# A change to a kernel

A Trainium2 kernel in Tile. Each change is traced through the code before it is run; then its result is given, and at the end why.

## The inputs

From the reference program:

~~~python
D_MODEL = 1024
BATCH = 1
SEQ = 1024
DEPTH = 2
ROPE_THETA = 10000.0
QBLOCK = 128
NORM_EPS = 1e-6
NEG_INF = -1e30
MLA_HEADS = 8
MLA_Q_LORA = 384
MLA_KV_LORA = 256
MLA_NOPE = 64
MLA_ROPE = 32
MLA_V = 64
SWA_HEADS = 8
SWA_KV_HEADS = 2
SWA_HD = 64
SWA_WINDOW = 128
DIFF_HEADS = 4
DIFF_HD = 64
FOX_HEADS = 8
FOX_HD = 64
FORGET_BIAS_MEAN = 3.0
EVEN_WIDTH = MLA_HEADS * MLA_V + SWA_HEADS * SWA_HD
ODD_WIDTH = DIFF_HEADS * 2 * DIFF_HD + FOX_HEADS * FOX_HD
EVEN_SPLITS = [MLA_Q_LORA, MLA_KV_LORA, MLA_ROPE, SWA_HEADS * SWA_HD,
               SWA_KV_HEADS * SWA_HD, SWA_KV_HEADS * SWA_HD, EVEN_WIDTH]
ODD_SPLITS = [DIFF_HEADS * 2 * DIFF_HD, DIFF_HEADS * 2 * DIFF_HD, DIFF_HEADS * 2 * DIFF_HD,
              FOX_HEADS * FOX_HD, FOX_HEADS * FOX_HD, FOX_HEADS * FOX_HD, FOX_HEADS, ODD_WIDTH]
EVEN_IN = sum(EVEN_SPLITS)
ODD_IN = sum(ODD_SPLITS)
kernel_name = 'hybrid_mla_swa_diff_fox_block'
_drawn_inputs = setup_inputs
def setup_inputs(seed: int = 0) -> dict:
    key = jax.random.key(seed)
    ks = jax.random.split(key, 20)
    n_even = (DEPTH + 1) // 2
    n_odd = DEPTH // 2
    def nrm(k, shape, std):
        return std * jax.random.normal(k, shape, jnp.float32)
    return {
        'x': nrm(ks[0], (BATCH, SEQ, D_MODEL), 1.0),
        'c': nrm(ks[1], (BATCH, D_MODEL), 1.0),
        'w_ada': nrm(ks[2], (DEPTH, D_MODEL, 3 * D_MODEL), 0.5 * D_MODEL ** -0.5),
        'b_ada': nrm(ks[3], (DEPTH, 3 * D_MODEL), 0.01),
        'g_pre': 1.0 + nrm(ks[4], (DEPTH, D_MODEL), 0.02),
        'g_post': 1.0 + nrm(ks[5], (DEPTH, D_MODEL), 0.02),
        'ev_w_in': nrm(ks[6], (n_even, D_MODEL, EVEN_IN), D_MODEL ** -0.5),
        'ev_q_norm': 1.0 + nrm(ks[7], (n_even, MLA_Q_LORA), 0.02),
        'ev_kv_norm': 1.0 + nrm(ks[8], (n_even, MLA_KV_LORA), 0.02),
        'ev_w_uq': nrm(ks[9], (n_even, MLA_Q_LORA, MLA_HEADS * (MLA_NOPE + MLA_ROPE)), MLA_Q_LORA ** -0.5),
        'ev_w_ukv': nrm(ks[10], (n_even, MLA_KV_LORA, MLA_HEADS * (MLA_NOPE + MLA_V)), MLA_KV_LORA ** -0.5),
        'ev_sinks': nrm(ks[11], (n_even, SWA_HEADS), 0.5),
        'ev_w_out': nrm(ks[12], (n_even, EVEN_WIDTH, D_MODEL), EVEN_WIDTH ** -0.5),
        'od_w_in': nrm(ks[13], (n_odd, D_MODEL, ODD_IN), D_MODEL ** -0.5),
        'od_forget_bias': FORGET_BIAS_MEAN + nrm(ks[14], (n_odd, FOX_HEADS), 0.5),
        'od_lambda': nrm(ks[15], (n_odd, 4, DIFF_HD), 0.1),
        'od_subln': 1.0 + nrm(ks[16], (n_odd, 2 * DIFF_HD), 0.02),
        'od_w_out': nrm(ks[17], (n_odd, ODD_WIDTH, D_MODEL), ODD_WIDTH ** -0.5),
    }
def setup_inputs(seed=0):
    import zlib
    import numpy as np
    out = dict(_drawn_inputs(seed))
    spreads = {}
    factors = {'b_ada': 3.006,
     'g_pre': 5.278,
     'g_post': 6.526,
     'ev_q_norm': 8.0,
     'ev_kv_norm': 8.0,
     'ev_sinks': 8.0,
     'od_subln': 8.0}
    for name, (base, spread) in spreads.items():
        noise = np.random.default_rng([zlib.crc32(name.encode()), seed]).standard_normal(out[name].shape)
        drawn = base * np.exp(spread * noise) if base else spread * noise
        out[name] = __import__('jax').numpy.asarray(drawn.astype(out[name].dtype))
    for name, factor in factors.items():
        out[name] = (out[name] * factor).astype(out[name].dtype)
    return out
~~~

## The kernel

This version passes the check below. Parts that the changes do not touch are left out, as marked.

~~~python
import math
from contextlib import ExitStack
import numpy as np
import concourse.bass as bass
import concourse.tile as tile
from concourse import mybir
from concourse._compat import with_exitstack
F32 = mybir.dt.float32
F32R = mybir.dt.float32r
BF16 = mybir.dt.bfloat16
AF = mybir.ActivationFunctionType
ALU = mybir.AluOpType
# ... lines 13 to 15 left out
BIG = 3.0e38
EPS = 1e-6
C = 512
LAM_INIT = 0.8 - 0.6 * math.exp(-0.3 * 1)
# ... lines 20 to 26 stand in the diff
        self.sb = ctx.enter_context(tc.tile_pool(name="sb", bufs=1))
        self.ps = ctx.enter_context(tc.tile_pool(name="ps", bufs=1, space=PSUM))
        self.dr = ctx.enter_context(tc.tile_pool(name="dr", bufs=1, space=DRAM))
        self.sb2 = None
# ... lines 31 to 33 left out
        self.ogd = d("ogd", [2, 8, 2, 128, C])
        self.gd = d("gd", [8, 2, 128, C])
        self.qd = d("qd", [4, 128, 1024])
        self.qrd = d("qrd", [2, 128, 1024])
        self.kd = d("kd", [4, 128, 1024])
        self.krd = d("krd", [32, 1024])
# ... lines 40 to 45 stand in the diff
        return pool.tile(shape, dt, name=f"{tag}_{self.n}", tag=tag, bufs=bufs or self.BUFS[tag])
    def tmp(self):
        return self.t("t", [128, C])
    def hl(self, tag):
        return self.t(tag, [128, C], F32R), self.t(tag, [128, C], F32R)
    def const(self, name, shape, dt=F32):
        return self.sb.tile(shape, dt, name=name, tag=name, bufs=1)
    PS = dict(S=2, pt=1, pj=2, o=1)
# ... lines 54 to 61 stand in the diff
        (lo_eng or nc.vector).tensor_tensor(out=lo, in0=src, in1=hi.bitcast(F32), op=ALU.subtract)
    def weight(self, ap, nk, m=128):
        nc = self.nc
        raw = self.t("wr", [128, 8, 128])
        hi = self.t("wh", [128, 8, 128], F32R)
        lo = self.t("wl", [128, 8, 128], F32R)
# ... lines 68 to 78 stand in the diff
                nxt = load(jobs[n + 1])
            for k0, nk, src, use in parts:
                both = self.psum("S") if dense else None
                for i, ch in enumerate(src):
                    p = both[:m, i * C:i * C + C] if dense else self.psum("pj")[:m]
                    for kc in range(nk):
                        sh, sl = src[ch][kc]
                        k = k0 + kc
                        nc.tensor.matmul(p, wh[:, k, :m], sh, start=(kc == 0), stop=False)
# ... lines 88 to 94 stand in the diff
        for x in tiles:
            s = self.tmp()
            nc.scalar.activation(s, x, AF.Square)
            if a is None:
                a = s
# ... lines 100 to 110 stand in the diff
        nc.scalar.activation(r, r, AF.Exp, scale=-0.5)
        nc.vector.tensor_tensor(out=w, in0=v, in1=r, op=ALU.mult)
        nc.vector.tensor_tensor(out=w, in0=w, in1=r, op=ALU.mult)
        nc.vector.tensor_scalar(w, w, -0.5, 1.5, op0=ALU.mult, op1=ALU.add)
        nc.vector.tensor_tensor(out=r, in0=r, in1=w, op=ALU.mult)
        return r
    def setup(self):
        nc, I = self.nc, self.I
# ... lines 119 to 126 left out
        nc.scalar.activation(th, self.v_c, AF.Tanh, scale=0.5)
# ... lines 128 to 131 left out
    def setup2(self):
        nc, I = self.nc, self.I
# ... lines 134 to 137 left out
        self.mask = self.const("mask", [128, 1024], BF16)
        nc.vector.memset(self.mask[:, :896], 0.0)
        nc.vector.tensor_copy(self.mask[:, 896:], tri[:, 128:256])
        self.smask = self.const("smask", [128, 256], BF16)
# ... lines 142 to 144 left out
        self.nsink = self.const("nsink", [128, 8])
# ... lines 146 to 148 left out
        l2 = self.t("sm8", [128, 8], bufs=1, pool=self.sb)
        for i in range(2):
# ... lines 151 to 153 left out
            nc.vector.tensor_reduce(out=l2[:, i:i + 1], in_=pr, axis=mybir.AxisListType.X, op=ALU.add)
        nc.scalar.activation(l2[:, 0:2], l2[:, 0:2], AF.Exp)
        self.nlam = self.const("nlam", [128, 1])
# ... lines 157 to 163 stand in the diff
        nc.sync.dma_start(self.rs, I["rs"])
    def ada(self, l, lo, hi, acc, raw):
        nc = self.nc
        n = (hi - lo) * 128
        a = acc()[:, :n]
        for kc in range(8):
# ... lines 170 to 182 left out
        for e in range(lo, hi, 4):
            m = self.mod[l][:, e:e + 4]
            if e // 8 == 1:
                nc.vector.scalar_tensor_tensor(out=m, in0=m, scalar=1.0, in1=self.v_gpre[:, l * 8 + e - 8:l * 8 + e - 4],
# ... lines 187 to 193 stand in the diff
            yield from self.ada(l, lo, lo + 4, slot, slot)
    def pre_norm(self, l, xs, r):
        nc = self.nc
        h = []
        for kc, x in enumerate(xs):
# ... lines 199 to 206 left out
    def rope(self, p, ch):
        nc = self.nc
        cs = slice(ch * C, ch * C + C)
# ... lines 210 to 217 left out
        return z
    def gate(self, p, dst):
        nc = self.nc
# ... lines 221 to 235 stand in the diff
        return pt
    def v_split(self, src, ch, V, heads, eng):
        nc = self.nc
        src = src.rearrange("p (b h d) -> p b h d", b=4, h=heads)
        hi = V[:, ch * 4:ch * 4 + 4, :, 0, :]
# ... lines 241 to 249 stand in the diff
        k0, k1 = keys
        o = 0
        while k0 < k1:
# ... lines 253 to 256 left out
            dst = S[:, o:o + w]
# ... lines 258 to 262 left out
            k0 = e
# ... lines 264 to 266 left out
    def soft(self, S, n, add, scale, init=BIG):
        nc = self.nc
        nm, l = self.small(), self.small()
        nc.vector.tensor_tensor_reduce(out=S[:, :n], in0=S[:, :n], in1=add, scale=-scale, scalar=init,
                                       op0=ALU.add, op1=ALU.min, accum_out=nm)
        P = self.t("p", [128, 1024])
        nc.scalar.activation(P[:, :n], S[:, :n], AF.Exp, bias=nm, scale=-1.0, accum_out=l)
        return P, l, nm
    def normalise(self, P, l, n):
        nc = self.nc
        r = self.small()
        nc.vector.reciprocal(r, l)
        nc.vector.tensor_scalar(P[:, :n], P[:, :n], r, None, op0=ALU.mult)
    def turn(self, blocks):
        nc = self.nc
        pt = self.psum("pt")
        for n, b in enumerate(blocks):
            nc.tensor.transpose(pt[:, n * 128:n * 128 + 128], b, self.ident)
        w = 128 * len(blocks)
        hi, lo = self.t("pt_h", [128, C], F32R), self.t("pt_l", [128, C], F32R)
        self.split(hi[:, :w], lo[:, :w], pt[:, :w])
        return hi, lo
    def pv64(self, o, V, h, kb, hi, lo, cols, qcols, start, stop):
        nc = self.nc
        w = V[:, kb, h].rearrange("p a d -> p (a d)")
        nc.tensor.matmul(o[:, qcols], w, hi[:, cols], start=start, stop=False)
        nc.tensor.matmul(o[:, qcols], w, lo[:, cols], start=False, stop=stop)
    def pv128(self, o, V, h, kb, hi, lo, cols, qcols, start, stop):
        nc = self.nc
# ... lines 296 to 353 stand in the diff
            z = self.tmp()
            self.nc.sync.dma_start(z, self.vd[n, ch])
            self.v_split(z, ch, V, 2, self.nc.gpsimd)
# ... lines 357 to 387 stand in the diff
        def qrope(w):
# ... lines 389 to 395 stand in the diff
                    t0, t1 = self.tmp(), self.tmp()
                    nc.vector.tensor_tensor(out=t0, in0=za, in1=ms[:, cs], op=ALU.mult)
                    nc.gpsimd.tensor_tensor(out=t1, in0=zb, in1=ms[:, cs], op=ALU.mult)
                    nc.vector.tensor_tensor(out=za, in0=za, in1=mc[:, cs], op=ALU.mult)
                    nc.gpsimd.tensor_tensor(out=zb, in0=zb, in1=mc[:, cs], op=ALU.mult)
                    nc.vector.tensor_tensor(out=za, in0=za, in1=t1, op=ALU.subtract)
                    nc.vector.tensor_tensor(out=zb, in0=zb, in1=t0, op=ALU.add)
# ... lines 403 to 425 stand in the diff
            g = self.tmp()
# ... lines 427 to 488 stand in the diff
        diff = u < 4
        heads = 1 if diff else 2
# ... lines 491 to 494 left out
        def qk(name):
            def use(ch, p):
                hi, lo = self.hl("qk")
                tiles(name)[ch] = (hi, lo)
                self.split(hi, lo, self.rope(p, ch) if diff else p)
            return use
# ... lines 501 to 507 stand in the diff
            tiles("g")[ch] = t
        e = u % 4
# ... lines 510 to 550 stand in the diff
        state = {}
        def use(ch, p):
            z, a, f = self.tmp()[:8], self.tmp()[:8], self.tmp()[:8]
# ... lines 554 to 560 left out
            nc.vector.tensor_tensor_scan(f, a, z, 0.0 if ch == 0 else last, op0=ALU.mult, op1=ALU.add)
            if ch == 0:
                nc.vector.tensor_copy(last, f[:, C - 1:C])
# ... lines 564 to 587 stand in the diff
        for u in range(8):
            raw = self.tmp()
# ... lines 590 to 593 left out
        acc = self.t("qk", [128, C])
        def use(_, p):
            y = self.t("qk", [128, C])
# ... lines 597 to 603 stand in the diff
        yield from self.project([(self.I["wout"][l, ft], 8, 128, [(0, 8, {ch: src}, use)]) for ft in range(8)], dense)
        self.acc = acc
# ... lines 606 to 614 left out
    @staticmethod
    def drain(g):
# ... lines 617 to 641 stand in the diff
        for c in a:
            yield c
            n += 1
            if n % every == 0:
                next(b, None)
    def run(self):
        nc, I = self.nc, self.I
# ... lines 649 to 651 left out
        with self.tc.tile_pool(name="early", bufs=1) as early:
            rs, xs = [], []
# ... lines 654 to 660 left out
            raw = lambda: self.t("raw", [128, 2048], bufs=5, pool=early)
            acc = lambda: self.t("acc", [128, 2048], bufs=1, pool=early)
            load_x(0)
            self.drain(self.ada(0, 0, 16, acc, raw))
# ... lines 665 to 667 left out
            rs.append(self.rstd(self.square_sum(xs[1], nc.gpsimd), 1024))
            h.append(self.pre_norm(0, xs[1], rs[1]))
# ... lines 670 to 677 stand in the diff
                dst[ch] = (hi, lo)
# ... lines 679 to 713 stand in the diff
        to_odd(1)
        units = [self.odd_unit(u, h) for u in range(8)]
        units[3][0].append(lambda chs: self.forget_sums(h))
# ... lines 717 to 731 stand in the diff
        self.drain(second)
        self.residual(1, ys[1], self.x1d, self.out)
# ... lines 734 to 755 left out
    fb = np.zeros((128, 1), f)
# ... lines 757 to 786 left out
    out["rs"] = np.tile(np.concatenate([-s.T, s.T]), (2, 1)).astype(f)
    c, s = _rope(32)
    out["mc"] = np.tile(c.T, (8, 1)).astype(f)
    out["ms"] = np.tile(s.T, (8, 1)).astype(f)
    out["mk"] = np.tile(np.concatenate([-s.T, s.T]), (4, 1)).astype(f)
# ... lines 792 to 811 left out
~~~

## The check

Each version is built for the chip and then run in the instruction-level simulator with its race detector on. The run must end, and the outputs must be finite and agree with the reference within bounds. A version can fail by a data race, a semaphore race, a deadlock, NaN or inf, wrong values, a read of memory that it has not written, or a refusal by the build. The simulator fills memory that was never written with NaN and refuses most reads of bytes that still belong to an earlier tile. Tile gives a tile its slot at its first write; tiles of one tag take their slots in the order in which the code first writes them, while other ready work may be reordered; a deadlock over slots is found when the kernel is built. The race detector takes semaphore waits and drains, with what follows from them, as order. Queue order serves between TensorE's matmuls and transposes, except in the row-tile case below; on another engine it does not order a compute instruction's write after an earlier compute instruction's read, whatever the distance. It also counts as data races, when nothing orders them, two engines on one PSUM bank and 32-partition quadrant, reads included; two matmuls from different row tiles of one tiling mode into one bank and quadrant; and two Pool instructions in which different Q7 cores both read or both write the same 16 partitions, the cores being counted from each operand's start partition. A wait on an engine's compute instruction covers its earlier compute instructions. Most reads of SBUF or PSUM bytes last written under another tensor's name are refused, padding included.

## Change 1, to the kernel above

~~~diff
--- before.py
+++ after.py
@@ -20,7 +20,7 @@
 SC64 = 64 ** -0.5
 SC96 = 96 ** -0.5
 class Trunk:
-    BUFS = dict(h=32, wr=2, wh=2, wl=2, qk=24, ad=2, v=2, p=3, pt_h=2, pt_l=2, g=4, t=6, x8=3, sm=24, oe=1)
+    BUFS = dict(h=32, wr=2, wh=2, wl=2, qk=20, ad=2, v=2, p=5, pt_h=2, pt_l=2, g=4, t=8, x8=2, sm=24, oe=2)
     def __init__(self, ctx, tc, I, out):
         self.tc, self.nc, self.I, self.out = tc, tc.nc, I, out
         self.ctx = ctx
@@ -40,6 +40,7 @@
         self.vd = d("vd", [5, 2, 128, C])
         self.fd = d("fd", [8, 1024])
     EARLY = ("h", "wr", "wh", "wl", "t", "x8", "sm", "ad")
+    PE = mybir.EngineType.PE
     def t(self, tag, shape, dt=F32, bufs=None, pool=None):
         self.n += 1
         pool = pool or (self.sb if tag in self.EARLY else self.sb2)
@@ -54,8 +55,8 @@
     def psum(self, tag):
         self.n += 1
         return self.ps.tile([128, 1024 if tag == "S" else C], F32, name=f"{tag}_{self.n}", tag=tag, bufs=self.PS[tag])
-    def small(self):
-        return self.t("sm", [128, 1])
+    def small(self, n=1):
+        return self.t("sm", [128, 4])[:, :n]
     def split(self, hi, lo, src, lo_eng=None):
         nc = self.nc
         nc.scalar.activation(hi, src, AF.Copy)
@@ -68,11 +69,12 @@
         nc.sync.dma_start(raw[:, :nk, :m], ap)
         self.split(hi[:, :nk, :m], lo[:, :nk, :m], raw[:, :nk, :m], nc.gpsimd)
         return hi, lo
-    def project(self, jobs, dense=False):
+    def project(self, jobs, dense=False, mark=None):
         nc = self.nc
         jobs = list(jobs)
         load = lambda j: self.weight(j[0], j[1], j[2])
         nxt = load(jobs[0])
+        late = []
         for n, (_, _, m, parts) in enumerate(jobs):
             wh, wl = nxt
             if n + 1 < len(jobs):
@@ -88,7 +90,15 @@
                         nc.tensor.matmul(p, wh[:, k, :m], sl, start=False, stop=False)
                         nc.tensor.matmul(p, wl[:, k, :m], sh, start=False, stop=(kc == nk - 1))
                         yield 0.65
-                    use(ch, p)
+                        if kc == 1 and late:
+                            late.pop(0)()
+                    f = use(ch, p)
+                    if f:
+                        late.append(f)
+            if mark and mark(n):
+                yield mark(n)
+        for f in late:
+            f()
     def square_sum(self, tiles, eng):
         nc = self.nc
         a = None
@@ -100,11 +110,12 @@
             else:
                 eng.tensor_tensor(out=a, in0=a, in1=s, op=ALU.add)
         return a
-    def rstd(self, sq, n):
-        nc = self.nc
-        p = self.psum("pj")
+    def rstd(self, sq, n, r=None):
+        nc = self.nc
+        p = self.psum("pt")
         nc.tensor.matmul(p, self.ones, sq, start=True, stop=True)
-        v, r = self.tmp(), self.tmp()
+        v = self.tmp()
+        r = self.tmp() if r is None else r
         w = sq
         nc.vector.tensor_scalar(v, p, 1.0 / n, EPS, op0=ALU.mult, op1=ALU.add)
         nc.scalar.activation(r, v, AF.Ln)
@@ -157,7 +168,7 @@
         nc.vector.scalar_tensor_tensor(out=self.nlam, in0=l2[:, 1:2], scalar=-LAM_INIT, in1=l2[:, 0:1],
                                        op0=ALU.add, op1=ALU.subtract)
         self.subl = self.const("subl", [128, 1])
-        nc.vector.tensor_scalar(self.subl, self.v_subln, 0.5 * (1.0 - LAM_INIT), None, op0=ALU.mult)
+        nc.vector.tensor_scalar(self.subl, self.v_subln, 1.0 - LAM_INIT, None, op0=ALU.mult)
         self.rc = self.const("rc", [128, 1024])
         self.rs = self.const("rs", [128, 1024])
         nc.sync.dma_start(self.rc, I["rc"])
@@ -187,7 +198,7 @@
                                                op0=ALU.add, op1=ALU.mult)
             elif e // 8 == 2:
                 g = self.v_gpost[:, l * 8 + e - 16:l * 8 + e - 12]
-                nc.vector.tensor_tensor(out=m, in0=m, in1=g, op=ALU.mult)
+                nc.vector.scalar_tensor_tensor(out=m, in0=m, scalar=0.5, in1=g, op0=ALU.mult, op1=ALU.mult)
     def ada_behind(self):
         slot = lambda: self.t("ad", [128, C])
         for l, lo in [(0, 16), (0, 20)] + [(1, 4 * i) for i in range(6)]:
@@ -221,15 +232,16 @@
         th = self.tmp()
         nc.scalar.activation(th, p, AF.Tanh, scale=0.5)
         nc.vector.scalar_tensor_tensor(out=dst, in0=th, scalar=1.0, in1=p, op0=ALU.add, op1=ALU.mult)
-    def spill(self, src, *dsts):
+    def spill(self, src, dst):
         z = self.tmp()
         self.nc.scalar.activation(z, src, AF.Copy)
-        for rows, d in dsts:
-            self.nc.sync.dma_start(d, z[rows])
-    def turned(self, p):
-        nc = self.nc
+        self.nc.sync.dma_start(dst, z)
+    def copied(self, p):
         z = self.tmp()
-        nc.scalar.activation(z, p, AF.Copy)
+        self.nc.scalar.activation(z, p, AF.Copy)
+        return z
+    def turn_tokens(self, z):
+        nc = self.nc
         pt = self.psum("pt")
         for i in range(4):
             nc.tensor.transpose(pt[:, i * 128:i * 128 + 128], z[:, i * 128:i * 128 + 128], self.ident)
@@ -241,9 +253,9 @@
         lo = V[:, ch * 4:ch * 4 + 4, :, 1, :]
         for h in range(heads):
             self.split(hi[:, :, h], lo[:, :, h], src[:, :, h], eng)
-    def scores(self, qs, ks, i, keys, causal=False):
-        nc = self.nc
-        S = self.psum("S")
+    def scores(self, qs, ks, i, keys, causal=False, S=None):
+        nc = self.nc
+        S = self.psum("S") if S is None else S
         qh, ql = qs[i // 4]
         b = (i % 4) * 128
         qh, ql = qh[:, b:b + 128], ql[:, b:b + 128]
@@ -296,58 +308,100 @@
         nc.tensor.matmul(o[:, qcols], V[:, kb, 0, 0], hi[:, cols], start=start, stop=False)
         nc.tensor.matmul(o[:, qcols], V[:, kb, 0, 0], lo[:, cols], start=False, stop=False)
         nc.tensor.matmul(o[:, qcols], V[:, kb, 0, 1], hi[:, cols], start=False, stop=stop)
-    def causal_pair(self, j, Ps, o, pv, V, h):
-        for g in range(j + 1):
-            k0, k1 = 2 * g, 2 * g + 1
-            blk = lambda i, k: Ps[i][:, k * 128:k * 128 + 128]
-            last = g == j
-            bl = [blk(0, k0), blk(1, k0)] + ([] if last else [blk(0, k1)]) + [blk(1, k1)]
-            hi, lo = self.turn(bl)
-            pv(o, V, h, k0, hi, lo, slice(0, 256), slice(0, 256), g == 0, False)
-            if last:
-                pv(o, V, h, k1, hi, lo, slice(256, 384), slice(128, 256), False, True)
-            else:
-                pv(o, V, h, k1, hi, lo, slice(256, 512), slice(0, 256), False, False)
-            yield 0.9
-    def finish64(self, o, g, dst):
-        nc = self.nc
-        t = self.t("oe", [128, 256])
-        for h in range(2):
-            r = slice(64 * h, 64 * h + 64)
-            q = slice(64 - 64 * h, 128 - 64 * h)
-            nc.scalar.activation(t[r], o[q, h * 256:h * 256 + 256], AF.Copy)
-            nc.vector.tensor_tensor(out=t[r], in0=o[r, h * 256:h * 256 + 256], in1=t[r], op=ALU.add)
-        nc.vector.scalar_tensor_tensor(out=dst, in0=t, scalar=0.5, in1=g, op0=ALU.mult, op1=ALU.mult)
-    def attend64(self, l, u, chunks, gates, one_head):
-        nc = self.nc
-        for c in chunks:
-            if c and len(chunks) > 1:
-                yield "half"
-            og = self.tmp()
-            g = gates(c)
-            for jj in range(2):
-                j = 2 * c + jj
-                o = self.psum("o")
-                for h in range(2):
-                    yield from one_head(h, j, o[:, h * 256:h * 256 + 256])
-                self.finish64(o, g[:, jj * 256:jj * 256 + 256], og[:, jj * 256:jj * 256 + 256])
-            nc.sync.dma_start(self.ogd[l, u, c], og)
-    def softmax_pair(self, j, scale, scores, add):
-        Ps = []
-        for i in (2 * j, 2 * j + 1):
-            n = 128 * (i + 1)
-            S = scores(i)
-            P, l, _ = self.soft(S, n, add(n), scale)
-            self.normalise(P, l, n)
-            Ps.append(P)
-            yield 0.162 * (i + 1)
-        return Ps
-    def load_gate(self, n):
-        def get(c):
-            g = self.t("g", [128, C])
-            self.nc.sync.dma_start(g, self.gd[n, c])
-            return g
-        return get
+    def causal_groups(self, j, Ps, o, pv, cost, V, h):
+        def group(g):
+            k0, k1, last = 2 * g, 2 * g + 1, g == j
+            n = 3 if last else 4
+            def turn():
+                blk = lambda i, k: Ps[i][:, k * 128:k * 128 + 128]
+                return self.turn([blk(0, k0), blk(1, k0)] + ([] if last else [blk(0, k1)]) + [blk(1, k1)])
+            def acc(hl):
+                hi, lo = hl
+                pv(o(), V(), h, k0, hi, lo, slice(0, 256), slice(0, 256), g == 0, False)
+                if last:
+                    pv(o(), V(), h, k1, hi, lo, slice(256, 384), slice(128, 256), False, True)
+                else:
+                    pv(o(), V(), h, k1, hi, lo, slice(256, 512), slice(0, 256), False, False)
+            return turn, 0.109 * n, acc, cost * n
+        return [group(g) for g in range(j + 1)]
+    def finish64(self, o, h, g, dst):
+        nc = self.nc
+        t = self.t("oe", [128, C])
+        r = slice(64 * h, 64 * h + 64)
+        q = slice(64 - 64 * h, 128 - 64 * h)
+        nc.scalar.activation(t[r], o[q], AF.Copy)
+        nc.vector.tensor_tensor(out=t[r], in0=o[r], in1=t[r], op=ALU.add)
+        nc.gpsimd.tensor_tensor(out=t[r], in0=t[r], in1=g[r], op=ALU.mult)
+        nc.sync.dma_start(dst[r], t[r])
+    def causal_items(self, c, h, scores, add, scale, V, done):
+        o = []
+        for j in (2 * c, 2 * c + 1):
+            Ps = {}
+            def s_op(i, e, Ps=Ps):
+                n = 128 * (i + 1)
+                P, l, _ = self.soft(scores(i), n, add(n), scale)
+                self.normalise(P, l, n)
+                Ps[e] = P
+            def get(jj=j % 2):
+                if not o:
+                    o.append(self.psum("o"))
+                return o[0][:, jj * 256:jj * 256 + 256]
+            yield ([(lambda i=i, e=e, f=s_op: f(i, e), 0.162 * (i + 1)) for e, i in enumerate((2 * j, 2 * j + 1))],
+                   self.causal_groups(j, Ps, get, self.pv64, 0.109, V, h),
+                   (lambda: done(o[0])) if j % 2 else None)
+    def pipe(self, items):
+        late = []
+        prev = None
+        items = iter(items)
+        def fetch():
+            for x in items:
+                if isinstance(x[0], str):
+                    yield x
+                else:
+                    return x
+            return None
+        cur = yield from fetch()
+        for f, c in cur[0]:
+            f()
+            yield c
+        while cur is not None:
+            nxt = yield from fetch()
+            ss = list(nxt[0]) if nxt else []
+            n = len(ss)
+            G = cur[1]
+            for gi, (turn, tc_, acc, ac) in enumerate(G):
+                st = turn()
+                yield tc_
+                while late:
+                    f = late.pop(0)()
+                    if f:
+                        late.append(f)
+                        break
+                while ss and n - len(ss) < n * (gi + 1) / len(G):
+                    f, c = ss.pop(0)
+                    f()
+                    yield c
+                if prev:
+                    yield from prev()
+                def prev(acc=acc, st=st, ac=ac, end=cur[2] if gi == len(G) - 1 else None):
+                    acc(st)
+                    if end:
+                        f = end()
+                        if isinstance(f, tuple):
+                            yield f
+                        elif f:
+                            late.append(f)
+                    yield ac
+            cur = nxt
+        yield from prev()
+        while late:
+            f = late.pop(0)()
+            if f:
+                late.append(f)
+    def load_gate(self, n, c):
+        g = self.t("g", [128, C])
+        self.nc.sync.dma_start(g, self.gd[n, c])
+        return g
     def load_v(self, n):
         V = self.t("v", [128, 8, 2, 2, 64], F32R)
         for ch in range(2):
@@ -357,31 +411,33 @@
         return V
     def even_first(self, h):
         nc, I = self.nc, self.I
-        mc, ms, mk = (self.t("x8", [128, 1024]) for _ in range(3))
+        mc, ms = (self.t("x8", [128, 1024]) for _ in range(2))
         nc.sync.dma_start(mc, I["mc"])
         nc.sync.dma_start(ms, I["ms"])
-        nc.sync.dma_start(mk, I["mk"])
-        zc, zk = [[], []], [[], []]
         cn, kn = [[], []], [[], []]
-        def keep(zs, n, g, dst):
+        sq, rq, rk = {}, {}, {}
+        def keep(i, n, g, dst, rs):
             def use(ch, p):
-                z = self.t("qk", [128, C])
-                nc.scalar.activation(z, p, AF.Copy)
-                zs[ch].append(z)
-                if len(zs[ch]) == n:
-                    r = self.rstd(self.square_sum(zs[ch], nc.vector), 128 * n)
-                    for i, z in enumerate(zs[ch]):
-                        nc.vector.scalar_tensor_tensor(out=z, in0=z, scalar=g[:, i:i + 1], in1=r,
-                                                       op0=ALU.mult, op1=ALU.mult)
-                        hi, lo = self.hl("qk")
-                        self.split(hi, lo, z, nc.gpsimd)
-                        dst[ch].append((hi, lo))
+                hi, lo = self.hl("qk")
+                dst[ch].append((hi, lo))
+                s = self.t("g", [128, C]) if i == 0 else self.tmp()
+                nc.scalar.activation(s, p, AF.Square)
+                nc.scalar.activation(hi, p, AF.Copy, scale=g[:, i:i + 1])
+                nc.vector.scalar_tensor_tensor(out=lo, in0=p, scalar=g[:, i:i + 1], in1=hi.bitcast(F32),
+                                               op0=ALU.mult, op1=ALU.subtract)
+                if i == 0:
+                    sq[ch] = s
+                else:
+                    nc.gpsimd.tensor_tensor(out=sq[ch], in0=sq[ch], in1=s, op=ALU.add)
+                if i == n - 1:
+                    rs[ch] = self.rstd(sq[ch], 128 * n, self.t("p", [128, 1024])[:, :C])
             return use
         def kr(ch, p):
             cs = slice(ch * C, ch * C + C)
-            a, b = self.tmp(), self.tmp()
+            a, b, mk = self.tmp(), self.tmp(), self.tmp()
+            nc.sync.dma_start(mk, I["mk"][:, cs])
             nc.vector.tensor_tensor(out=a[64:96], in0=p[64:96], in1=mc[64:96, cs], op=ALU.mult)
-            nc.vector.tensor_tensor(out=b[64:96], in0=p[96:128], in1=mk[96:128, cs], op=ALU.mult)
+            nc.vector.tensor_tensor(out=b[64:96], in0=p[96:128], in1=mk[96:128], op=ALU.mult)
             nc.vector.tensor_tensor(out=a[64:96], in0=a[64:96], in1=b[64:96], op=ALU.add)
             nc.sync.dma_start(self.krd[:, cs], a[64:96])
         half = {}
@@ -389,7 +445,7 @@
             def use(ch, p):
                 cs = slice(ch * C, ch * C + C)
                 t = self.tmp()
-                nc.scalar.activation(t, p, AF.Copy)
+                nc.vector.tensor_tensor(out=t, in0=p, in1=rq[ch], op=ALU.mult)
                 half[w, ch] = t
                 if w == 1:
                     za, zb = half[0, ch], t
@@ -403,23 +459,29 @@
                     nc.sync.dma_start(self.qrd[0, :, cs], za)
                     nc.sync.dma_start(self.qrd[1, :, cs], zb)
             return use
-        def to(d):
-            return lambda ch, p: self.spill(p, (slice(0, 128), d[:, ch * C:ch * C + C]))
+        def to(d, r):
+            def use(ch, p):
+                z = self.tmp()
+                nc.vector.tensor_tensor(out=z, in0=p, in1=r[ch], op=ALU.mult)
+                nc.sync.dma_start(d[:, ch * C:ch * C + C], z)
+            return use
         def v(n):
             def use(ch, p):
-                self.spill(self.turned(p), (slice(0, 128), self.vd[n, ch]))
+                z = self.tmp()
+                nc.vector.tensor_tensor(out=z, in0=p, in1=rk[ch], op=ALU.mult)
+                return lambda: self.spill(self.turn_tokens(z), self.vd[n, ch])
             return use
         w, wl = I["wev"], I["wl"]
         hh = {0: h[0], 1: h[1]}
         full = lambda n, use: (w[n], 8, 128, [(0, 8, hh, use)])
-        jobs = [full(10 + i, keep(zc, 3, self.v_qn, cn)) for i in range(3)]
-        jobs += [full(13 + i, keep(zk, 2, self.v_kvn, kn)) for i in range(2)]
+        jobs = [full(10 + i, keep(i, 3, self.v_qn, cn, rq)) for i in range(3)]
+        jobs += [full(13 + i, keep(i, 2, self.v_kvn, kn, rk)) for i in range(2)]
         jobs += [full(15, kr)]
         jobs += [self.gate_job(h, 16 + u, u) for u in range(2)]
         cc, kk = {0: cn[0], 1: cn[1]}, {0: kn[0], 1: kn[1]}
         jobs += [(I["wqr"], 6, 128, [(3 * i, 3, cc, qrope(i)) for i in range(2)])]
         for u in range(4):
-            jobs += [(wl[u], 7, 128, [(0, 3, cc, to(self.qd[u])), (3, 2, kk, to(self.kd[u])), (5, 2, kk, v(u))])]
+            jobs += [(wl[u], 7, 128, [(0, 3, cc, to(self.qd[u], rq)), (3, 2, kk, to(self.kd[u], rk)), (5, 2, kk, v(u))])]
         return jobs
     def gate_job(self, h, wn, n):
         def use(ch, p):
@@ -427,62 +489,94 @@
             self.gate(p, g)
             self.nc.sync.dma_start(self.gd[n, ch], g)
         return (self.I["wev"][wn], 8, 128, [(0, 8, {0: h[0], 1: h[1]}, use)])
-    def latent_unit(self, u):
-        nc = self.nc
-        qs, ks = [], []
-        for hh in range(2):
-            hd = 2 * u + hh
-            for dst, parts in ((qs, [(0, 64, self.qd[u, 64 * hh:64 * hh + 64])] +
-                                [(64 + 16 * e, 80 + 16 * e, self.qrd[e, 16 * hd:16 * hd + 16]) for e in range(2)]),
-                               (ks, [(0, 64, self.kd[u, 64 * hh:64 * hh + 64]), (64, 96, self.krd[:, :])])):
-                raw = self.t("x8", [128, 1024])
-                for a, b, d in parts:
-                    nc.sync.dma_start(raw[a:b], d)
-                both = []
-                for ch in range(2):
-                    hi, lo = self.hl("qk")
-                    self.split(hi[:96], lo[:96], raw[:96, ch * C:ch * C + C], nc.gpsimd)
-                    both.append((hi[:96], lo[:96]))
-                dst.append(both)
-        V = self.load_v(u)
-        yield 0
-        def head(hh, j, o):
-            Ps = yield from self.softmax_pair(j, SC96, lambda i: self.scores(qs[hh], ks[hh], i, (0, i + 1)),
-                                              lambda n: self.mask[:, 1024 - n:])
-            yield from self.causal_pair(j, Ps, o, self.pv64, V, hh)
-        yield from self.attend64(0, u, range(2), self.load_gate(u), head)
-    def window_unit(self, u, c, qs, ks, V):
-        nc = self.nc
-        def head(hh, j, o):
-            r = slice(64 * hh, 64 * hh + 64)
+    def load_latent(self, u, hh):
+        nc = self.nc
+        hd = 2 * u + hh
+        out = []
+        for parts in ([(0, 64, self.qd[u, 64 * hh:64 * hh + 64])] +
+                      [(64 + 16 * e, 80 + 16 * e, self.qrd[e, 16 * hd:16 * hd + 16]) for e in range(2)],
+                      [(0, 64, self.kd[u, 64 * hh:64 * hh + 64]), (64, 96, self.krd[:, :])]):
+            raw = self.t("x8", [128, 1024])
+            for a, b, d in parts:
+                nc.sync.dma_start(raw[a:b], d)
+            both = []
+            for ch in range(2):
+                hi, lo = self.hl("qk")
+                self.split(hi[:96], lo[:96], raw[:96, ch * C:ch * C + C], nc.gpsimd)
+                both.append((hi[:96], lo[:96]))
+            out.append(both)
+        return out
+    def latent_items(self):
+        nxt = self.load_latent(0, 0)
+        Vn = self.load_v(0)
+        for hd in range(8):
+            u, hh = divmod(hd, 2)
+            qs, ks = nxt
+            if hh == 0:
+                V = Vn
+                g = [self.load_gate(u, c) for c in range(2)]
+            for c in range(2):
+                if c and hd < 7:
+                    nxt = self.load_latent(*divmod(hd + 1, 2))
+                    if hh:
+                        Vn = self.load_v(u + 1)
+                yield from self.causal_items(c, hh, lambda i, q=qs, k=ks: self.scores(q, k, i, (0, i + 1)),
+                                             lambda n: self.mask[:, 1024 - n:], SC96, lambda V=V: V,
+                                             lambda o, u=u, c=c, hh=hh, g=g: self.finish64(o, hh, g[c], self.ogd[0, u, c]))
+    def window_items(self, c, qw, ks, V):
+        for u in range(4):
+            yield ("need", f"qw{u}")
+            g = self.load_gate(4 + u, c)
+            for hh in range(2):
+                yield self.window_item(u, c, hh, qw[u], ks, V, g)
+    def window_item(self, u, c, hh, qs, ks, V, g):
+        nc = self.nc
+        r = slice(64 * hh, 64 * hh + 64)
+        hd = u + 4 * hh
+        sink, nsink = self.v_sinks[:, hd:hd + 1], self.nsink[:, hd:hd + 1]
+        st = {}
+        def s_op():
             q_ = {c: tuple(a[r] for a in qs[c])}
             k_ = [(a[r], b[r]) for a, b in ks]
-            hd = u + 4 * hh
-            sink = self.v_sinks[:, hd:hd + 1]
-            Ps = []
-            for i in (2 * j, 2 * j + 1):
-                keys = (max(i - 1, 0), i + 1)
-                n = 128 * (keys[1] - keys[0])
-                S = self.scores(q_, k_, i, keys)
-                P, l, nm = self.soft(S, n, self.smask[:, 256 - n:], SC64, init=self.nsink[:, hd:hd + 1])
-                e = self.small()
-                nc.scalar.activation(e, nm, AF.Exp, bias=sink)
-                nc.vector.tensor_tensor(out=l, in0=l, in1=e, op=ALU.add)
-                self.normalise(P, l, n)
-                Ps.append(P)
-                yield 0.35
-            b = lambda P, c: P[:, c * 128:c * 128 + 128]
-            if j == 0:
-                bl = [b(Ps[0], 0), b(Ps[1], 0), b(Ps[1], 1)]
-            else:
-                bl = [b(Ps[0], 1), b(Ps[1], 0), b(Ps[1], 1), b(Ps[0], 0)]
-            hi, lo = self.turn(bl)
-            self.pv64(o, V, hh, 2 * j, hi, lo, slice(0, 256), slice(0, 256), True, False)
-            if j:
-                self.pv64(o, V, hh, 2 * j - 1, hi, lo, slice(384, 512), slice(0, 128), False, False)
-            self.pv64(o, V, hh, 2 * j + 1, hi, lo, slice(256, 384), slice(128, 256), False, True)
-            yield 0.9
-        yield from self.attend64(0, 4 + u, [c], self.load_gate(4 + u), head)
+            S = self.psum("S")
+            P = self.t("p", [128, 1024])
+            nm, l = self.small(4), self.small(4)
+            for n in range(4):
+                i = 4 * c + n
+                a = 256 * n + (0 if i else 128)
+                s = S[:, a:256 * n + 256]
+                w = 256 * n + 256 - a
+                self.scores(q_, k_, i, (max(i - 1, 0), i + 1), S=s)
+                nc.vector.tensor_tensor_reduce(out=s, in0=s, in1=self.smask[:, 256 - w:], scale=-SC64, scalar=nsink,
+                                               op0=ALU.add, op1=ALU.min, accum_out=nm[:, n:n + 1])
+                nc.scalar.activation(P[:, a:a + w], s, AF.Exp, bias=nm[:, n:n + 1], scale=-1.0, accum_out=l[:, n:n + 1])
+            e, rr = self.small(4), self.small(4)
+            nc.scalar.activation(e, nm, AF.Exp, bias=sink)
+            nc.vector.tensor_tensor(out=l, in0=l, in1=e, op=ALU.add)
+            nc.vector.reciprocal(rr, l)
+            for n in range(4):
+                a = 256 * n + (0 if c or n else 128)
+                nc.vector.tensor_scalar(P[:, a:256 * n + 256], P[:, a:256 * n + 256], rr[:, n:n + 1], None, op0=ALU.mult)
+            st["P"] = P
+        def group(jj):
+            j = 2 * c + jj
+            def turn():
+                b = lambda n: st["P"][:, (4 * jj + n) * 128:(4 * jj + n) * 128 + 128]
+                return self.turn([b(1), b(2), b(3)] + ([b(0)] if j else []))
+            def acc(hl):
+                hi, lo = hl
+                if jj == 0:
+                    st["o"] = self.psum("o")
+                o = st["o"][:, jj * 256:jj * 256 + 256]
+                self.pv64(o, V, hh, 2 * j, hi, lo, slice(0, 256), slice(0, 256), True, False)
+                if j:
+                    self.pv64(o, V, hh, 2 * j - 1, hi, lo, slice(384, 512), slice(0, 128), False, False)
+                self.pv64(o, V, hh, 2 * j + 1, hi, lo, slice(256, 384), slice(128, 256), False, True)
+            return turn, 0.436, acc, 0.436
+        def done():
+            self.finish64(st["o"], hh, g, self.ogd[0, 4 + u, c])
+            return ("mark", "window0") if (u, hh, c) == (3, 1, 0) else None
+        return [(s_op, 1.3)], [group(0), group(1)], done
     def odd_unit(self, u, h):
         nc, I = self.nc, self.I
         st = {}
@@ -501,7 +595,8 @@
         def v(ch, p):
             if ch == 0:
                 st["V"] = self.t("v", [128, 8, heads, 2, 128 // heads], F32R)
-            self.v_split(self.turned(p), ch, st["V"], heads, nc.vector)
+            z, V = self.copied(p), st["V"]
+            return lambda: self.v_split(self.turn_tokens(z), ch, V, heads, nc.vector)
         def g(ch, p):
             t = self.t("g", [128, C])
             self.gate(p, t)
@@ -510,41 +605,48 @@
         first = (0, 4, 8, 24) if diff else (12, 16, 20, 28)
         jobs = [lambda chs, f=f, use=use: (I["wod"][f + e], 8, 128, [(0, 8, {c: h[c] for c in chs}, use)])
                 for f, use in zip(first, (qk("q"), qk("k"), v, g))]
-        return jobs, (self.diff_attention if diff else self.forget_attention)(u, st)
-    def diff_attention(self, u, st):
+        return jobs, lambda: (self.diff_items if diff else self.forget_items)(u, st)
+    def diff_items(self, u, st):
         nc = self.nc
         for c in range(2):
-            qs, ks, V, g = st["q"], st["k"], st["V"], st["g"]
-            if c:
-                yield "half"
-            o = self.psum("o")
-            for jj in range(2):
-                j = 2 * c + jj
-                Ps = []
-                for i in (2 * j, 2 * j + 1):
+            o = []
+            for j in (2 * c, 2 * c + 1):
+                Ps, maps = {}, {}
+                def s_op(e, i, m, Ps=Ps, maps=maps):
                     n = 128 * (i + 1)
-                    two_maps = []
-                    for m in range(2):
-                        r = slice(64 * m, 64 * m + 64)
-                        S = self.scores([(a[r], b[r]) for a, b in qs], [(a[r], b[r]) for a, b in ks], i, (0, i + 1))
-                        two_maps.append(self.soft(S, n, self.mask[:, 1024 - n:], SC64))
-                        yield 0.162 * (i + 1)
-                    (P1, l1, _), (P2, l2, _) = two_maps
-                    r1, r2 = self.small(), self.small()
-                    nc.vector.reciprocal(r1, l1)
-                    nc.vector.reciprocal(r2, l2)
-                    nc.vector.tensor_tensor(out=r2, in0=r2, in1=self.nlam, op=ALU.mult)
-                    nc.vector.tensor_scalar(P2[:, :n], P2[:, :n], r2, None, op0=ALU.mult)
-                    nc.vector.scalar_tensor_tensor(out=P1[:, :n], in0=P1[:, :n], scalar=r1, in1=P2[:, :n],
-                                                   op0=ALU.mult, op1=ALU.add)
-                    Ps.append(P1)
-                yield from self.causal_pair(j, Ps, o[:, jj * 256:jj * 256 + 256], self.pv128, V, 0)
-            z = self.tmp()
-            nc.scalar.activation(z, o, AF.Copy)
-            r = self.rstd(self.square_sum([z], None), 128)
-            nc.vector.scalar_tensor_tensor(out=z, in0=z, scalar=self.subl, in1=r, op0=ALU.mult, op1=ALU.mult)
-            nc.gpsimd.tensor_tensor(out=z, in0=z, in1=g[c], op=ALU.mult)
-            nc.sync.dma_start(self.ogd[1, u, c], z)
+                    r = slice(64 * m, 64 * m + 64)
+                    S = self.scores([(a[r], b[r]) for a, b in st["q"][:i // 4 + 1]],
+                                    [(a[r], b[r]) for a, b in st["k"][:i // 4 + 1]], i, (0, i + 1))
+                    P, l, _ = self.soft(S, n, self.mask[:, 1024 - n:], SC64)
+                    ri = self.small()
+                    nc.vector.reciprocal(ri[:, :1], l)
+                    if m == 0:
+                        maps[e] = P, ri
+                    else:
+                        P1, r1 = maps[e]
+                        nc.vector.tensor_tensor(out=ri[:, :1], in0=ri[:, :1], in1=self.nlam, op=ALU.mult)
+                        nc.vector.tensor_scalar(P[:, :n], P[:, :n], ri[:, :1], None, op0=ALU.mult)
+                        nc.vector.scalar_tensor_tensor(out=P1[:, :n], in0=P1[:, :n], scalar=r1[:, :1], in1=P[:, :n],
+                                                       op0=ALU.mult, op1=ALU.add)
+                        Ps[e] = P1
+                def get(jj=j % 2, o=o):
+                    if not o:
+                        o.append(self.psum("o"))
+                    return o[0][:, jj * 256:jj * 256 + 256]
+                def done(c=c, o=o):
+                    z, s = self.tmp(), self.tmp()
+                    nc.scalar.activation(z, o[0], AF.Copy)
+                    nc.scalar.activation(s, z, AF.Square)
+                    def later():
+                        r = self.rstd(s, 128)
+                        nc.vector.scalar_tensor_tensor(out=z, in0=z, scalar=self.subl, in1=r, op0=ALU.mult, op1=ALU.mult)
+                        nc.gpsimd.tensor_tensor(out=z, in0=z, in1=st["g"][c], op=ALU.mult)
+                        nc.sync.dma_start(self.ogd[1, u, c], z)
+                    return later
+                yield ([(lambda e=e, i=i, m=m, f=s_op: f(e, i, m), 0.162 * (i + 1))
+                        for e, i in enumerate((2 * j, 2 * j + 1)) for m in range(2)],
+                       self.causal_groups(j, Ps, get, self.pv128, 0.162, lambda: st["V"], 0),
+                       done if j % 2 else None)
     def forget_sums(self, h):
         nc = self.nc
         last = self.const("flast", [8, 1])
@@ -564,24 +666,29 @@
             nc.vector.tensor_scalar(z, f, -8.0, None, op0=ALU.mult)
             nc.sync.dma_start(self.fd[:, ch * C:ch * C + C], z)
         return (self.I["wff"], 8, 8, [(0, 8, {0: h[0], 1: h[1]}, use)])
-    def forget_attention(self, u, st):
-        nc = self.nc
-        qs, ks, V, g = st["q"], st["k"], st["V"], st["g"]
+    def forget_items(self, u, st):
+        nc = self.nc
         fb = []
         for hh in range(2):
             t = self.t("x8", [128, 1024])
             hd = 2 * (u - 4) + hh
             nc.sync.dma_start(t, self.fd[hd:hd + 1, :].to_broadcast([128, 1024]))
             fb.append(t)
-        yield 0
-        def head(hh, j, o):
-            r = slice(64 * hh, 64 * hh + 64)
-            q_ = [(a[r], b[r]) for a, b in qs]
-            k_ = [(a[r], b[r]) for a, b in ks]
-            Ps = yield from self.softmax_pair(j, SC64, lambda i: self.scores(q_, k_, i, (0, i + 1), causal=True),
-                                              lambda n: fb[hh][:, :n])
-            yield from self.causal_pair(j, Ps, o, self.pv64, V, hh)
-        yield from self.attend64(1, u, range(2), lambda c: g[c], head)
+        for c in range(2):
+            for hh in range(2):
+                r = slice(64 * hh, 64 * hh + 64)
+                def scores(i, r=r):
+                    return self.scores([(a[r], b[r]) for a, b in st["q"][:i // 4 + 1]],
+                                       [(a[r], b[r]) for a, b in st["k"][:i // 4 + 1]], i, (0, i + 1), causal=True)
+                def done(o, c=c, hh=hh):
+                    self.finish64(o, hh, st["g"][c], self.ogd[1, u, c])
+                    return ("mark", "odd0") if (u, c, hh) == (7, 0, 1) else None
+                yield from self.causal_items(c, hh, scores, lambda n, f=fb[hh]: f[:, :n], SC64, lambda: st["V"], done)
+    def odd_items(self, units):
+        for u, (_, make) in enumerate(units):
+            yield ("need", f"u{u}")
+            yield from make()
+            yield ("mark", f"a{u}")
     def mix_out(self, l, ch, ys, dense):
         nc = self.nc
         src = []
@@ -597,7 +704,7 @@
             n = len(ys)
             nc.scalar.activation(y, p, AF.Copy, scale=self.mod[l][:, 16 + n:17 + n])
             s = self.tmp() if n else acc
-            nc.scalar.activation(s, p, AF.Square)
+            nc.scalar.activation(s, p, AF.Square, scale=0.5)
             if n:
                 nc.gpsimd.tensor_tensor(out=acc, in0=acc, in1=s, op=ALU.add)
             ys.append(y)
@@ -617,25 +724,24 @@
         for _ in g:
             pass
     @staticmethod
-    def until_half(g):
-        for c in g:
-            if c == "half":
-                return
-    @staticmethod
     def weave(main, total_main, fill, total_fill):
-        a = b = 0.0
-        fill = iter(fill)
-        for c in main:
-            if c == "half":
-                continue
-            a += c
-            while b < a / total_main * total_fill:
-                x = next(fill, None)
-                if x is None:
-                    break
-                b += x
-        for _ in fill:
-            pass
+        marks = set()
+        side = [[main, 0.0, total_main], [fill, 0.0, total_fill]]
+        def step(k):
+            x = next(side[k][0], None)
+            if x is None:
+                side[k][0] = None
+            elif isinstance(x, float):
+                side[k][1] += x
+            elif x[0] == "mark":
+                marks.add(x[1])
+            else:
+                while x[1] not in marks:
+                    assert side[1 - k][0] is not None, x
+                    step(1 - k)
+        while side[0][0] or side[1][0]:
+            live = [k for k in range(2) if side[k][0]]
+            step(min(live, key=lambda k: side[k][1] / side[k][2]))
     @staticmethod
     def both(a, b, every):
         n = 0
@@ -670,8 +776,10 @@
             self.setup2()
         self.sb2 = self.ctx.enter_context(self.tc.tile_pool(name="sb2", bufs=1))
         behind = self.ada_behind()
-        self.drain(self.both(self.project(self.even_first(h), dense=True), behind, 6))
+        self.drain(self.both(self.project(self.even_first(h), dense=True), behind, 2))
+        self.drain(behind)
         ks, qw = [None, None], [[None, None] for _ in range(4)]
+        ys = [[], []]
         def ropes(dst):
             def use(ch, p):
                 hi, lo = self.hl("qk")
@@ -679,35 +787,33 @@
                 self.split(hi, lo, self.rope(p, ch))
             return use
         def v(ch, p):
-            self.spill(self.turned(p), (slice(0, 128), self.vd[4, ch]))
+            z = self.copied(p)
+            return lambda: self.spill(self.turn_tokens(z), self.vd[4, ch])
         hh = {0: h[0], 1: h[1]}
         full = lambda n, use: (I["wev"][n], 8, 128, [(0, 8, hh, use)])
-        rest = [self.gate_job(h, 16 + u, u) for u in (2, 3)] + [self.gate_job(h, 6 + u, 4 + u) for u in range(4)]
-        rest += [full(1, v), full(0, ropes(ks))]
-        for u in range(4):
-            m = [rest[0:2], rest[2:4], rest[4:6], rest[6:8]][u]
-            self.weave(self.latent_unit(u), 24.0, self.both(self.project(m), behind, 3), 20.8)
-        self.drain(behind)
-        V = None
-        for u in range(4):
-            job = self.project([full(2 + u, ropes(qw[u]))])
-            if u == 0:
-                self.drain(job)
-                V = self.load_v(4)
-            else:
-                self.weave(self.window_unit(u - 1, 0, qw[u - 1], ks, V), 6.4, job, 10.4)
-        self.drain(self.window_unit(3, 0, qw[3], ks, V))
-        ys = [[], []]
-        def win1():
-            for u in range(4):
-                yield from self.window_unit(u, 1, qw[u], ks, V)
-        self.weave(win1(), 26.0, self.mix_out(0, 0, ys[0], False), 41.6)
+        def fill():
+            jobs = [self.gate_job(h, 16 + u, u) for u in (2, 3)] + [full(1, v)]
+            jobs += [self.gate_job(h, 6 + u, 4 + u) for u in range(4)]
+            yield from self.project(jobs)
+            yield ("need", "latent")
+            yield from self.project([full(0, ropes(ks))] + [full(2 + u, ropes(qw[u])) for u in range(4)],
+                                    mark=lambda n: ("mark", f"qw{n - 1}") if n else None)
+            yield ("need", "window0")
+            yield from self.mix_out(0, 0, ys[0], False)
+        def main():
+            yield from self.latent_items()
+            yield ("mark", "latent")
+            yield ("need", "qw0")
+            V = self.load_v(4)
+            for c in range(2):
+                yield from self.window_items(c, qw, ks, V)
+        with self.tc.manual_schedule(engines={self.PE}):
+            self.weave(self.pipe(main()), 150.0, fill(), 170.0)
         h = []
         def to_odd(ch):
             self.residual(ch, ys[ch], I["x"], self.x1d)
             h.append(self.pre_norm(1, ys[ch], self.rstd(self.square_sum(ys[ch], nc.vector), 1024)))
         second = self.mix_out(0, 1, ys[1], True)
-        acc = self.acc
         next(second)
         to_odd(0)
         self.drain(second)
@@ -717,15 +823,21 @@
         j0, j1 = units[0][0], units[1][0]
         self.drain(self.project([j([0]) for j in j0 + j1[:2]], dense=True))
         self.drain(self.project([j([1]) for j in j0], dense=True))
-        for u in range(7):
-            jobs = [j([0, 1]) for j in units[u + 1][0]]
-            if u == 0:
-                jobs = [j([0]) for j in j1[2:]] + [j([1]) for j in j1]
-            self.weave(units[u][1], 26.0, self.project(jobs), 41.6)
+        def fill_odd():
+            yield ("mark", "u0")
+            for u in range(1, 8):
+                if u > 1:
+                    yield ("need", f"a{u - 2}")
+                jobs = [j([0, 1]) for j in units[u][0]]
+                if u == 1:
+                    jobs = [j([0]) for j in j1[2:]] + [j([1]) for j in j1]
+                yield from self.project(jobs)
+                yield ("mark", f"u{u}")
+            yield ("need", "odd0")
+            yield from self.mix_out(1, 0, ys[0], False)
         ys = [[], []]
-        last = units[7][1]
-        self.until_half(last)
-        self.weave(last, 17.0, self.mix_out(1, 0, ys[0], False), 41.6)
+        with self.tc.manual_schedule(engines={self.PE}):
+            self.weave(self.pipe(self.odd_items(units)), 194.0, fill_odd(), 343.0)
         second = self.mix_out(1, 1, ys[1], True)
         next(second)
         self.residual(0, ys[0], self.x1d, self.out)
~~~

### Trace

1. The hunks in the diff's order.
- `BUFS`: qk 24→20, p 3→5, t 6→8, x8 3→2, oe 1→2. `small` takes n columns of a [128, 4] tile.
- `project`: a `late` list and `mark`. `rstd`: PSUM tag pj→pt, optional `r`.
- `subl`, the g_post part of `mod`, and the square in `mix_out`: the factor 0.5 moves.
- `spill`, `copied`, `turn_tokens`: the transpose is split from the copy. `scores` takes an S.
- `causal_groups`, `finish64` (oe grows from [128, 256] to [128, C]), `causal_items`, `pipe`.
- `even_first`: raw latents, with `rq`/`rk` applied after the next projection. x8 holds two tiles; sums sit in g, results in p.
- Latent, window, diff and forget items, `weave` with marks, and PE under `manual_schedule`.

2. The factor 0.5. `finish64` and diff's `subl` no longer carry it, so `src` in `mix_out` is doubled. The mod entry is multiplied by 0.5 and `Square` has `scale=0.5`, so both y and the sum of squares come back. The arithmetic holds.

3. Deferred norm. Is any latent left without its rstd? `keep` makes hi = g·p and lo = g·p − hi. `qrope` and `to(self.qd[u], rq)` multiply by `rq[ch]`; `to(self.kd[u], rk)` and `v` multiply by `rk[ch]`. The ones matmul gives r on all 128 partitions, so a per-token factor commutes with the projection. `kr` reads h, which needs none. Four r tiles hold four of the five p slots and four sums use the four g slots. Closed.

4. Window item. For c = 0, n = 0, a = 128 and w = 128, so P columns 128:256 are written. `turn` takes b(1), b(2), b(3) for j = 0, hence block 0 is never read. For jj = 1 the blocks are 4..7: b(0) is query 2j with key 2j−1, b(1) is 2j/2j, b(2) is 2j+1/2j, b(3) is 2j+1/2j+1. The `pv64` column ranges agree. All four columns of nm and l are written before `e` reads nm.

5. PSUM o. The second jj starts with start=True on the same bank. The Trainium skill's PSUM page says this clears bits, not data, and jj = 0 has received its last matmul by then. The first half survives.

6. qk slots. A latent head holds 2·2·2 = 8 tiles, two heads 16. After "latent", ks take 4 and qw 16: exactly 20, and head 7's score matmuls were emitted before the mark, because the last group empties `ss`. `mix_out(0, 0)` needs 9 tiles while ks (4) and qw chunk 1 (8) still live, leaving 8 slots. The ninth waits for window u = 0, c = 1. Those PE instructions wait for S and p only, so the wait ends. The odd phase holds two units, 16 tiles, then 8 + 9 = 17.

7. p and pt_h slots. In diff, cur holds 2, next holds two P1 and one P2: 5 of 5. Turn g is emitted before acc g−1 but after acc g−2, so two pt_h tiles suffice.

8. Could a V write hold the only pt slot while PE must first reach an older acc? Unit u's v follows q and k, 20.8 of fill cost, about 11.8 of main cost at 194/343. Unit u−2's remaining groups at mark a{u−2} cost 15·0.271 = 4.1. At a0 main stands near 0.089 and fill near 0.091; at later marks `need` pushes fill up to or past main (0.212, 0.364, 0.485, 0.606, 0.728). Main passes those groups before v. No cycle shows.

9. Marks. "need latent" steps main to its mark; "need qw0" steps fill, whose gates 4..7 and vd[4] are emitted earlier, with `late` emptied at project end. window0 comes from (3, 1, 0) and odd0 from (7, 0, 1). Reads of gates 4..7, vd[4] and ogd thus follow their writes in the trace.

10. Space. Do the new counts fit? Per partition, the change is qk −8192, p +8192, t +4096, x8 −4096, oe 1024→4096, so +3072. The total seems near the limit, so it is added in bytes.
- `sb`: h 32·2048 = 65536; wr, wh, wl 3·2·4096 = 24576; t 8·2048 = 16384; x8 2·4096 = 8192; ad 4096; sm 24·16 = 384, or 768 if each is padded to 32 bytes. Sum 119168 or 119552.
- `sb2`: qk 20·2048 = 40960; v 2·8192 = 16384 (8·2·2·64 floats); p 5·4096 = 20480; pt_h and pt_l 8192; g 8192; oe 4096. Sum 98304.
- Printed constants, also in `sb`: mask 2048, smask 512, rc 4096, rs 4096. Sum 10752.
The sum is 228224 without sm padding or 228608 with it. That corrects any looser figure.

11. The Trainium skill's SBUF page gives 224 KiB active on trn2, 229376 bytes, before any descriptor scratch. That leaves 1152 or 768 bytes. Still to hold: `self.ident` and `self.ones`, both used with 128 partitions of fp32 data; as [128, 128] fp32 each is 512, together 1024. Then `nsink` 32, `mod` two by 24 columns 192, `nlam`, `subl`, sm8, and the v_ vectors (`v_gpre` and `v_gpost` cover two layers, 16 columns, 64 bytes each). That is at least 1024 + 32 + 192 + 128 + 32 = 1408, over either remainder. The creating lines of ident, ones and mod are left out, so their exact shapes rest on their uses.

12. Does the same sum refute the passing version? It held 3072 bytes less: about 226.6 to 227 thousand, which fits under 229376 with room for the small tiles. So the count agrees with a pass there. It also shows that the full 16 KiB scratch is not subtracted. `early` is closed before `sb2` opens and cannot be blamed or credited.

13. Weighing. Arithmetic, slots, marks and PE order hold as far as printed. The one place that does not close is the SBUF total: with ident and ones it passes 224 KiB by a few hundred bytes, and this would be met at the build, before any run. The margin is small and hangs on unprinted shapes. The forecast is a refusal for lack of SBUF space.

Verdict before the run: the build refuses it (chance of passing: 36 in 100).

### Result

The version was refused by the build.

~~~text
ValueError: Not enough space for pool "sb2" with 96 kb per partition, max_allocated=0 in MemoryType.SB. There was 93.5625 kb per partition left
  Pool allocated at kernel.py:777
  line 920, in kernel: trunk_kernel(tc, aps, out)
~~~

## Trying a fix

Steps 10, 11 and 13 found this: step 10's `sb2` sum, 98304 bytes, is the message's 96 kb, against 93.5625 left. A repair must recover 2.4375 KiB; taking one 2 KiB slot each from `t` and `oe` recovers 4 KiB and leaves `p` and `qk` alone.

~~~diff
--- before.py
+++ after.py
@@ -21,5 +21,5 @@
 SC96 = 96 ** -0.5
 class Trunk:
-    BUFS = dict(h=32, wr=2, wh=2, wl=2, qk=20, ad=2, v=2, p=5, pt_h=2, pt_l=2, g=4, t=8, x8=2, sm=24, oe=2)
+    BUFS = dict(h=32, wr=2, wh=2, wl=2, qk=20, ad=2, v=2, p=5, pt_h=2, pt_l=2, g=4, t=7, x8=2, sm=24, oe=1)
     def __init__(self, ctx, tc, I, out):
         self.tc, self.nc, self.I, self.out = tc, tc.nc, I, out
~~~

`sb2` falls to 94 KiB and the smaller `t` in `sb` raises the room left to 95.5625 KiB. `finish64` holds one `oe` tile and ends its use before another is written. Printed uses of `t` peak at about five: `qrope`, or diff's z, s, v and r beside one late z. Left-out temporaries in `rope`, or a race that the refusal hid, remain the risk; passing is favoured. Chance of passing: 80 in 100.

The patched version passed the check.

The pass confirms that the space now suffices and that seven `t` slots and one `oe` slot deadlock nowhere; the patched version was not run on a chip. The patch cures the fault for the check. It gives up one of the two added `t` slots and the second `oe` slot, so two `finish64` outputs no longer overlap. The `oe` cut alone would leave 448 bytes missing; `t=6` with two `oe` slots would also fit, untested.

## Why change 1 failed

The deciding rule, that a pool must fit in what the open pools leave, comes from the message. Before the change `sb2` held 95232 bytes, and `t` and `x8` in `sb` trade evenly, so the older kernel fitted with likely 576 bytes to spare. In `sb2` four `qk` tiles pay exactly for two more `p` tiles; nothing pays for `oe`, which goes from 1024 to 4096 bytes.

On a chip. The build refuses this version, so no program exists and nothing reaches a chip.

The trace in hindsight. The forecast was right. Steps 10 to 12 decided it: the `sb2` sum is exact, and so is the +3072. Step 13 is false in "by a few hundred bytes": the shortfall is 2496 bytes. Step 11 rested on left-out lines for the shapes of `ident`, `ones` and `mod`, and listed only a floor of 1408. Against 229376 bytes, the message leaves at most 3264 for everything in `sb` beyond the 130304 counted with sm padded. The result settles that the full 16 KiB scratch is not subtracted, since 212992 − 95808 = 117184 is less than the 119168 bytes counted in `sb` alone. The patched version's pass shows no second fault that the check finds behind the refusal.

To carry over. When a change trades buffer counts between tags in a nearly full SBUF, add up each pool in bytes before and after, counting widened tile shapes as well as counts, and compare the growth with the room the earlier version had left.
